# A change to a kernel

A Trainium2 kernel in raw Bass. Each change is traced through the code before it is run; then its result is given, and at the end why.

## The inputs

From the reference program:

~~~python
D_MODEL = 1024
BATCH = 1
SEQ = 256
DEPTH = 2
GRID_W = 64
CTX_LEN = 256
HEAD_DIM = 64
BLOCK = 128
WINDOW = 128
ROPE_BASE = 10000.0
NORM_EPS = 1e-6
NEG_INF = -1e30
N_BRANCH = 4
BRANCH_WIDTH = 256
RW_HEADS = 4
RW_WIDTH = RW_HEADS * HEAD_DIM
RW_DECAY_LORA = 64
RW_AAA_LORA = 64
RW_MV_LORA = 32
RW_GATE_LORA = 128
RW_GN_EPS = 64e-5
SW_HEADS = 4
SW_KV_HEADS = 2
MLA_HEADS = 4
MLA_NOPE = 64
MLA_ROPE = 32
MLA_V = 64
MLA_Q_RANK = 256
MLA_KV_RANK = 128
GA_HEADS = 4
GA_KV_HEADS = 2
D_FF = 3584
N_EXPERTS = 8
TOP_K = 2
D_FF_EXPERT = 3584
MOE_BLOCK = 128
IN_WIDTHS = (4 * RW_WIDTH,
             SW_HEADS * HEAD_DIM, SW_KV_HEADS * HEAD_DIM, SW_KV_HEADS * HEAD_DIM,
             MLA_Q_RANK, MLA_KV_RANK, MLA_ROPE,
             GA_HEADS * HEAD_DIM, GA_KV_HEADS * HEAD_DIM, GA_KV_HEADS * HEAD_DIM,
             N_BRANCH * D_MODEL)
kernel_name = 'hybrid_flow_backbone'
~~~

The reference program's inputs, by name, type and shape:

~~~text
x: float32 [1, 256, 1024]
c: float32 [1, 1024]
ctx: float32 [1, 256, 1024]
c_ctx: float32 [1024]
w_mod: float32 [2, 1024, 6144]
b_mod: float32 [2, 6144]
norm1: float32 [2, 1024]
norm2: float32 [2, 1024]
w_in: float32 [2, 1024, 6560]
w_branch: float32 [2, 4, 256, 1024]
w_out: float32 [2, 1024, 1024]
rw_mu: float32 [2, 2, 1024]
rw_w0: float32 [2, 2, 256]
rw_w1: float32 [2, 2, 256, 64]
rw_w2: float32 [2, 2, 64, 256]
rw_a0: float32 [2, 2, 256]
rw_a1: float32 [2, 2, 256, 64]
rw_a2: float32 [2, 2, 64, 256]
rw_v0: float32 [1, 256]
rw_v1: float32 [1, 256, 32]
rw_v2: float32 [1, 32, 256]
rw_g1: float32 [2, 256, 128]
rw_g2: float32 [2, 128, 256]
rw_k_k: float32 [2, 256]
rw_k_a: float32 [2, 256]
rw_r_k: float32 [2, 256]
rw_ln_w: float32 [2, 256]
rw_ln_b: float32 [2, 256]
sw_sink: float32 [2, 4]
mla_q_norm: float32 [2, 256]
mla_w_uq: float32 [2, 256, 384]
mla_kv_norm: float32 [2, 128]
mla_w_ukv: float32 [2, 128, 512]
ga_q_norm: float32 [2, 64]
ga_k_norm: float32 [2, 64]
ffn_w1: float32 [1, 1024, 3584]
ffn_w3: float32 [1, 1024, 3584]
ffn_w2: float32 [1, 3584, 1024]
moe_router: float32 [1, 1024, 8]
moe_w1: float32 [1, 8, 1024, 3584]
moe_w3: float32 [1, 8, 1024, 3584]
moe_w2: float32 [1, 8, 3584, 1024]
final_norm: float32 [1024]
~~~

## The kernel

This version passes the check below. Parts that the changes do not touch are left out, as marked.

~~~python
import numpy as np
import concourse.bass as bass
from concourse import mybir
from contextlib import ExitStack
P = 128
D = 1024
KD = D // P
CTX = 256
LAT = 256
TOK = CTX + LAT
DEPTH = 2
UW = 2048
UC = UW // KD
RING = 4
MOE_RING = 7
HALF = UW // 2
CH = 128
NCH = TOK // CH
HD = 64
EXPERTS = 8
FF = 3584
FT = FF // P
PAIRS = FF // UC
SLOTS = 128
MOE_UNITS = 3 * PAIRS
AHEAD = 3
SMALL = SLOTS // 2
BIG_PASSES = (1, 2)
# ... lines 29 to 35 stand in the diff
F32 = mybir.dt.float32
I32 = mybir.dt.int32
F32R = mybir.dt.float32r
VEC = {}
_n = 0
for _name, _w in (("c", 8), ("cc", 8), ("b_mod", 96), ("norm1", 16), ("norm2", 16), ("final", 8), ("mu", 32),
                  ("w0", 8), ("a0", 8), ("v0", 2), ("k_k", 4), ("k_a", 4), ("r_k", 4), ("ln_w", 4), ("ln_b", 4),
                  ("mla_q", 4), ("mla_kv", 2), ("ga_q", 2), ("ga_k", 2), ("sink", 8), ("eps", 1), ("eps_kk", 1),
                  ("eps_gn", 1)):
    VEC[_name] = _n
    _n += _w
NVEC = _n
SM = {}
_n = 0
for _name, _w in (("w1", 256), ("a1", 256), ("g1", 256), ("v1", 64), ("w2", 256), ("a2", 256), ("g2", 256),
                  ("v2", 256), ("uq", 768), ("ukv", 512)):
    SM[_name] = _n
    _n += _w
NSM = _n
CN = {}
_n = 0
for _name, _w in (("ones", 128), ("sel", 4), ("ident", 128), ("heads", 128), ("rot64", 128), ("rot96", 128), ("tri", 128),
                  ("cos64", 256), ("sin64", 256), ("cos96", 256), ("sin96", 256), ("band", 512),
                  ("strict0", 128), ("strict1", 128), ("incl0", 128), ("incl1", 128),
                  ("near0", 64), ("near1", 64), ("far0", 64), ("far1", 64), ("eye64", 64), ("iota", 256), ("lane8", 8), ("sel8", 8)):
    CN[_name] = _n
    _n += _w
NCN = _n
FIRST_CN = CN["heads"]
PROJ_UNITS, MERGE_UNITS, OUT_UNITS = 10, 20, 4
MIXER_UNITS = PROJ_UNITS + MERGE_UNITS + OUT_UNITS
FFN_IN_UNITS, FFN_OUT_UNITS = 2 * PAIRS, FT // 2
NORM_MOD_COUNT = 5
EARLY_RING = 4
DENSE_UNITS = EARLY_RING + 2 * (MOD_UNITS - 2 * D // UC) + 2 * D // UC - NORM_MOD_COUNT + 2 * MIXER_UNITS + FFN_IN_UNITS + FFN_OUT_UNITS
EARLY_MODS = 2 * D // UC
EARLY_ORDER = [m for pair in range(EARLY_MODS // 2) for m in (pair, EARLY_MODS // 2 + pair)]
NORM_MODS = ([(1, EARLY_MODS + n) for n in range(3)], [(1, EARLY_MODS + 3 + n) for n in range(2)])
NORM_MOD_TILES = ((0, 4, 16), (30, 34))
assert NORM_MOD_COUNT == sum(len(mods) for mods in NORM_MODS)
ATTENTION_MODS = ([(0, m) for m in range(EARLY_MODS, MOD_UNITS)] + [(1, m) for m in range(EARLY_MODS)],
                  [(1, m) for m in range(EARLY_MODS + NORM_MOD_COUNT, MOD_UNITS)])
ATTENTION_IN = [EARLY_RING + PROJ_UNITS]
ATTENTION_IN.append(ATTENTION_IN[0] + len(ATTENTION_MODS[0]) + MERGE_UNITS + OUT_UNITS + FFN_IN_UNITS + FFN_OUT_UNITS
                    + PROJ_UNITS)
MOD_AT = {(0, m): n for n, m in enumerate(EARLY_ORDER[:EARLY_RING])}
for _at, _mods in zip(ATTENTION_IN, ATTENTION_MODS):
    MOD_AT.update({lm: _at + n for n, lm in enumerate(_mods)})
LAYER_UNITS = tuple([at - PROJ_UNITS + u for u in range(PROJ_UNITS)] + [at + len(mods) + u for u in range(rest)]
                    for at, mods, rest in zip(ATTENTION_IN, ATTENTION_MODS,
                                              (MERGE_UNITS + OUT_UNITS + FFN_IN_UNITS + FFN_OUT_UNITS,
                                               MERGE_UNITS + OUT_UNITS)))
assert LAYER_UNITS[1][-1] == DENSE_UNITS - 1
HALVES = [(u, b) for units in LAYER_UNITS for u in units for b in range(2)]
LAYER_END = (2 * len(LAYER_UNITS[0]), len(HALVES))
LAYER_START = (0, LAYER_END[0])
ATT_AT, GATE_AT = 8, 2 * PROJ_UNITS
OUT_AT = GATE_AT + 2 * MERGE_UNITS
FFN_AT = 2 * MIXER_UNITS
DOWN_AT = FFN_AT + 2 * FFN_IN_UNITS
NORM_MOD_AT = DENSE_UNITS + EXPERTS * MOE_UNITS
EARLY_AT = NORM_MOD_AT + NORM_MOD_COUNT
ALL_UNITS = EARLY_AT + EARLY_MODS - EARLY_RING
assert MOE_UNITS % MOE_RING == 0 and MOE_UNITS % AHEAD == 0 and len(SPLIT) % AHEAD == 0
NT = 44
R_, K_, V_, Z_ = 8, 10, 12, 14
KK_, G_, KS_, TMP_ = 0, 2, 4, 6
TH_, AH_, GH_, VH_ = 16, 17, 18, 19
LW_, Q_, A_, KDIR_ = 20, 22, 24, 26
HATS_ = 28
Y_, VT_ = 18, 14
BK_, E0_, E1_, D8_, FG_, M_, AR2_ = 6, 20, 21, 23, 24, 36, 40
SPARE = {LW_: 4, Q_: 6, A_: 8, KDIR_: 10, TMP_: 12}
SWQ, SWK, SWV, CQ, CKV, KPE, GAQ, GAK, GAV = 8, 10, 11, 12, 14, 15, 16, 18, 19
# ... lines 110 to 130 left out
    def tick(self, sem, *step):
        by = 1 + self.left_out.pop(sem.name, 0)
        self.count[sem.name] = self.count.get(sem.name, 0) + by
        self.marks[step] = (sem.name, self.count[sem.name])
        return sem, by
# ... lines 136 to 143 left out
def backbone(nc, wstream, small, vecs, consts, router, xin, out, known):
# ... lines 145 to 147 left out
    with ctx:
# ... lines 149 to 152 left out
        ring = sb("ring", [P, RING, UW])
# ... lines 154 to 183 left out
        bank = [ctx.enter_context(nc.psum_tensor(f"bank{i}", [P, TOK], F32)) for i in range(8)]
# ... lines 185 to 195 left out
        tick = book.tick
# ... lines 197 to 263 left out
        def token_blocks(cols):
            return list(enumerate(range(cols.start, cols.stop, P)))
# ... lines 266 to 308 left out
        def norm_mods(part_):
            return list(enumerate(NORM_MODS[part_])), ((5, 6, 7), (1, 2))[part_]
# ... lines 311 to 314 left out
        def split_units(wide):
            return list(range(MOE_UNITS)) if wide else SPLIT
        def high_turn(q, wide):
            return split_units(wide).index(q)
        def split_here(q, wide):
            return q in split_units(wide)[AHEAD:]
        def high_before(q, wide):
            return split_units(wide)[high_turn(q, wide) - AHEAD]
        more_high = part("more_weights_high", [P, UW], tile_at(37))
        def moe_high(q):
            a = q % AHEAD
# ... lines 326 to 347 left out
        ys = part("y_rows_high", [P, D], tile_at(21))
        yl = part("y_rows_low", [P, D], tile_at(41))
        slot_gate = rs[:, 0:1]
        pm = T(23).rearrange("p (g t s) -> p g t s", g=2, t=2)
        ptg = part("slot_rows", [P, LAT], tile_at(24))
        e_products, e_scalars, e_vectors = sem("e_products"), sem("e_scalars"), sem("e_vectors")
        moe_used = sem("moe_used")
        half_out, half_added = sem("half_out"), sem("half_added")
        by_name.update({s.name: s for s in (e_products, e_scalars, e_vectors, moe_used)})
# ... lines 357 to 362 left out
        BOUNDARY = [("y kept", 0), ("y kept", 1), ("gathered low", 0), ("gathered low", 1)] + \
            [(name, q) for name in ("next high", "next low") for q in range(AHEAD - (name == "next low"))]
        def is_small(i):
            return not isinstance(i, int) or i not in BIG_PASSES
        def small_turn(i):
            return PAIRS * (i if isinstance(i, int) and i == 0 else i - len(BIG_PASSES))
# ... lines 369 to 379 left out
        def _(sp):
# ... lines 381 to 431 left out
            begun = SPLIT[AHEAD - 1] + 1
# ... lines 433 to 447 left out
        def _(pe):
# ... lines 449 to 508 left out
            def first_modulation():
                unread(30, 3, P)
                pe.wait_ge(*done("csil rest"))
# ... lines 512 to 1065 left out
            def merge(l):
# ... lines 1067 to 1120 left out
                if l:
                    pe.wait_ge(*done("logit rows kept"))
# ... lines 1123 to 1132 left out
            def dense_ffn(l):
                pe.wait_ge(*done("mod", *NORM_MODS[0][-1]))
                for p in range(PAIRS):
# ... lines 1136 to 1216 left out
            def scatter_rows(g):
                for c in range(2):
                    cols = slice((2 * g + c) * P, (2 * g + c + 1) * P)
                    mm(bank[g % 2][:, c * LAT:(c + 1) * LAT], ys[:, cols], ptg[:, :], True, False)
                    ins = mm(bank[g % 2][:, c * LAT:(c + 1) * LAT], yl[:, cols], ptg[:, :], False, True)
                return ins
            def expert_pass(i, wide_next=False):
# ... lines 1224 to 1226 left out
                def here(*step):
                    return in_pass(i, kind, *step)
                def before(*step):
                    return in_pass(i - 1, *step)
                def by_unit(q, factors, low_done):
                    low = moe_slot(q)[1]
                    if not wide and q in UNSPLIT:
# ... lines 1234 to 1263 left out
                def scatter_last(g):
                    if g < 2:
                        pe.wait_ge(*before("y kept", g))
# ... lines 1267 to 1270 left out
                for p in range(PAIRS):
                    for b in range(2):
# ... lines 1273 to 1280 left out
                        by_unit(q, [(bank[3 + p % 2][:], (xh[:, 4 * b + k, :], xl[:, 4 * b + k, :]),
                                     slice(k * TOK, (k + 1) * TOK), b == 0 and k == 0, b == 1 and k == 3)
                                    for k in range(4)],
                                None if not wide and q in UNSPLIT else
                                here("low", q) if high_turn(q, wide) >= AHEAD - 1 else
# ... lines 1286 to 1288 left out
                    if wide and p or p == PAIRS - 1:
# ... lines 1290 to 1305 left out
                for b in range(2):
                    pe.wait_ge(*(here("added", 3) if b else here("gates kept")))
                    gather_tokens(b, slots_next).then_inc(*tick(e_products, kind, "gathered", b))
                for q in range(PAIRS):
                    if q == 0:
                        pe.wait_ge(*here("hidden low", PAIRS - 5))
                    if q >= PAIRS - 4:
                        pe.wait_ge(*here("hidden low", q))
                    by_unit(2 * PAIRS + q,
                            [(bank[6 + n][:], (gh[:, 2 * q + c, :], gl[:, 2 * q + c, :]),
                              slice(c * D + n * 512, c * D + n * 512 + 512), q == 0 and c == 0, q == PAIRS - 1 and c == 1)
                             for c in range(2) for n in range(2)],
                            None if not wide and 2 * PAIRS + q in UNSPLIT else here("low", 2 * PAIRS + q))
                    if q == LAST_TURN:
                        turn_hidden(PAIRS - 1)
# ... lines 1321 to 1330 left out
            for b in range(2):
                for t in range(2):
                    pe.wait_ge(*done("tokens kept", 2 * t + b))
# ... lines 1334 to 1343 left out
            for g in range(4):
                if g >= 2:
                    pe.wait_ge(*done("last added", g - 2))
                else:
                    pe.wait_ge(*in_pass(again + (EXPERTS - 1), "y kept", g))
# ... lines 1349 to 1355 left out
        def _(act):
# ... lines 1357 to 1370 left out
            def squares(tag, cols, after, b=0, first_weights=None, begin=KD):
# ... lines 1372 to 1382 left out
                if tag == ("n2", 1):
                    act.wait_ge(*done("logit rows"))
                    f(T(ROWS)[:, 0:LAT], bank[5][:, 0:LAT], ACT.Copy).then_inc(*tick(scalars, "logit rows kept"))
# ... lines 1386 to 1459 left out
            def first_high(q):
                act.wait_ge(moe_loaded[SPLIT[q]], 16)
                f(moe_high(q), moe_slot(SPLIT[q])[0], ACT.Copy).then_inc(*tick(scalars, "first high", q))
# ... lines 1463 to 1769 left out
                            act.wait_ge(*done("used", at + DOWN_AT + k - 4))
                            hidden_high(k)
            for i in (0, 2, 1, 3):
                act.wait_ge(*done("tokens turned", i))
                f(ftm[:, i // 2, i % 2 * 512:i % 2 * 512 + 512], bank[TURN_BANK[i]][:], ACT.Copy)\
                    .then_inc(*tick(scalars, "tokens kept", i))
            first_high(AHEAD - 1)
            def expert_pass(i, wide_next=False):
                wide = not is_small(i)
                kind = "wide" if wide else "small"
                to = slice(0, SLOTS if wide else SMALL)
                book.again(e_scalars)
                def here(*step):
                    return in_pass(i, kind, *step)
                def before(*step):
                    return in_pass(i - 1, *step)
                def keep(o, src, after, *name):
                    act.wait_ge(*here(*after))
                    f(o, src, ACT.Copy).then_inc(*tick(e_scalars, kind, *name))
                def high(q):
                    if not split_here(q, wide):
                        book.leave_out(e_scalars)
                        return
                    act.wait_ge(moe_loaded[q % MOE_RING], i * (16 * MOE_UNITS // MOE_RING) + 16 * (q // MOE_RING + 1))
                    act.wait_ge(*here("spent", high_before(q, wide)))
                    f(moe_high(high_turn(q, wide)), moe_slot(q)[0], ACT.Copy).then_inc(*tick(e_scalars, kind, "high", q))
                def next_high(q):
                    u = split_units(wide_next)[q]
                    act.wait_ge(moe_loaded[u], (i + 1) * (16 * MOE_UNITS // MOE_RING) + 16)
                    act.wait_ge(*here("spent", split_units(wide)[q - AHEAD]))
                    f(moe_high(q), moe_slot(u)[0], ACT.Copy).then_inc(*tick(e_scalars, kind, "next high", q))
                def keep_hidden(p):
                    keep(gh[:, 2 * p:2 * p + 2, to],
                         bank[5 - 3 * (p % 2)][:, 0:LAT].rearrange("p (k t) -> p k t", k=2)[:, :, to], ("hidden turned", p),
                         "hidden kept", p)
                def gate(p):
                    act.wait_ge(*here("spent", 2 * p + 1))
                    if p >= 2:
                        act.wait_ge(*here("hidden", p - 2))
                    f(gact[:, p % 2, :], bank[3 + p % 2][:, 0:UC], ACT.Silu).then_inc(*tick(e_scalars, kind, "silu", p))
                def second_half(p):
                    act.wait_ge(*here("spent", 2 * p + 1))
                    if p >= 2:
                        act.wait_ge(*here("hidden", p - 2))
                    f(halves_of[p % 2], bank[3 + p % 2][SMALL:SLOTS, :], ACT.Copy).then_inc(half_out, 1)
                def small_gate(p):
                    act.wait_ge(half_added, small_turn(i) + (p + 1))
                    f(gact[to, p % 2, :], halves_of[p % 2][:, 0:UC], ACT.Silu).then_inc(*tick(e_scalars, kind, "silu", p))
                f(es[:, 2:3], V("eps"), ACT.Silu)
                for p in range(PAIRS):
                    high(2 * p + AHEAD)
                    if wide:
                        gate(p)
                    else:
                        if p >= 2:
                            keep_hidden(p - 2)
                        second_half(p)
                    high(2 * p + AHEAD + 1)
                    if not wide:
                        small_gate(p)
                    if wide and p or p == PAIRS - 1:
                        keep_hidden(p - 1)
                    if p == 5:
                        act.wait_ge(*here("gates turned"))
                        f(slot_gate, bank[0][:, LAT:LAT + 1], ACT.Copy)
                        keep(ptg[:, :], bank[0][:, 0:LAT], ("gates turned",), "gates kept")
                for b in range(2):
                    slots_next = SLOTS if wide_next else SMALL
                    act.wait_ge(*here("spent", 2 * PAIRS - 1))
                    keep(xh[:, 4 * b:4 * b + 4, 0:slots_next],
                         bank[b][:, 0:4 * slots_next].rearrange("p (k t) -> p k t", k=4), ("gathered", b),
                         "gathered kept", b)
                for q in range(2 * PAIRS + AHEAD, MOE_UNITS):
                    high(q)
# ... lines 1844 to 1850 stand in the diff
                            f(ys[:, n * 512:(n + 1) * 512], bank[6 + n][:], ACT.Copy, scale=slot_gate)\
                                .then_inc(*tick(e_scalars, kind, "y high", n))
                    next_high(q)
                act.wait_ge(*here("next high", AHEAD - 1))
                f(es[:, 3:4], V("eps"), ACT.Copy)
                pass_end(e_scalars, kind)
            for b in range(2):
                act.wait_ge(*done("first gathered", b))
                f(xh[:, 4 * b:4 * b + 4, 0:SMALL], bank[b][:, 0:4 * SMALL].rearrange("p (k t) -> p k t", k=4), ACT.Copy)\
                    .then_inc(*tick(scalars, "first kept", b))
            own()
            act.sem_inc(e_scalars, per_pass(e_scalars))
            act.wait_ge(*done("top two"))
            f(topd[:], topd[:], ACT.Exp).then_inc(*tick(scalars, "top exp"))
            for i in range(BIG_PASSES[-1] + 1):
                expert_pass(i, i + 1 in BIG_PASSES)
            with act.Fori(BIG_PASSES[-1] + 1, EXPERTS) as i:
                expert_pass(i)
            act.wait_ge(*done("over"))
            again = act.value_load(over_i[0:1, 0:1], min_val=0, max_val=AGAIN)
            with act.If(again > 0):
                with act.Fori(0, again) as j:
                    expert_pass(j + EXPERTS)
            squares(("final",), slice(CTX, TOK), (1, 2), 2)
        @block.vector
        def _(dve):
            vx = nc.vector
            def own():
                dve.wait_ge(vectors, book.reached(vectors))
            def step(ins, *name):
                ins.then_inc(*tick(vectors, *name))
            fresh = [0]
            def chain(ins):
                fresh[0] += 1
                ins.then_inc(*tick(vectors, "chain", fresh[0]))
                own()
            def gains(l, which, pair=None):
                first, count = (0, KD) if pair is None else (2 * pair, 2)
                dve.wait_ge(*done("mod", l, (MOD_UNITS - 1 if which else EARLY_MODS - 1) if pair is None else
                                  EARLY_MODS // 2 + pair))
                sc = modT[:, l, 24 * which + 8 + first:24 * which + 8 + first + count, :]
                g = V(("norm1", "norm2")[which], KD * l + first, count).unsqueeze(2).to_broadcast([P, count, 2])
                step(vx.scalar_tensor_tensor(gain[:, l, which, first:first + count], sc, 1.0, g, ALU.add, ALU.mult),
                     "gains", l, which, first // 2)
                if pair is None:
                    for other in range(1, KD // 2):
                        book.same(("gains", l, which, 0), ("gains", l, which, other))
            def diagonal(tag, cols):
                n = len(token_blocks(cols))
                dve.wait_ge(*done("root", tag))
                chain(vx.reciprocal(token_root[:, 0:n], token_root[:, 0:n]))
                step(vx.tensor_tensor(T(NR[tag[0]])[:, cols].rearrange("p (t j) -> p t j", t=n),
                                      C("ident").unsqueeze(1).to_broadcast([P, n, P]),
                                      token_root[:, 0:n].unsqueeze(2).to_broadcast([P, n, P]), ALU.mult), "diagonal", tag)
            def logits():
                dve.wait_ge(*done("logits"))
                for t in range(2):
                    ins = vx.scalar_tensor_tensor(logit[:, t, :], bank[7][:, t * EXPERTS:(t + 1) * EXPERTS],
                                                  token_root[:, t:t + 1], shift_logit[:], ALU.mult, ALU.add)
                chain(ins)
            def pick_largest(n):
                pick = (pick1, pick2)[n]
                chain(vx.reduce_max(top[:, n, :], logit[:], AX.X))
                chain(vx.tensor_tensor(pick[:], logit[:], top[:, n, :].unsqueeze(2).to_broadcast([P, 2, 8]), ALU.is_equal))
            def count_equal(n):
                pick = (pick1, pick2)[n]
                for t in range(2):
                    ins = vx.tensor_tensor_scan(scan8[:, t, :], C("ones", 8), pick[:, t, :], 0.0, ALU.mult, ALU.add)
                chain(ins)
            def keep_first(n):
                pick = (pick1, pick2)[n]
                chain(vx.scalar_tensor_tensor(pick[:], scan8[:], 1.5, pick[:], ALU.is_lt, ALU.mult))
            def route_beside(k):
# ... lines 1924 to 1933 left out
                if k == 5:
                    step(vx.tensor_tensor(picked[:], pick1[:], pick2[:], ALU.add), "picks")
                    step(vx.tensor_tensor(topd[:], top[:, 1, :], top[:, 0, :], ALU.subtract), "top two")
# ... lines 1937 to 1986 left out
            def scale_x(tag, cols, l=None, stage=None):
                if tag == ("n2", 1):
                    vx.memset(pass_rank[:], -1.0)
                    vx.memset(pass_gate[:], 0.0)
                    vx.memset(ys[:, :].bitcast(F32), 0.0)
# ... lines 1992 to 2005 left out
            def weights_low(upto):
                while split[0] < upto:
# ... lines 2008 to 2011 left out
                    step(vx.tensor_tensor(ring_low[:, u % RING, cols], ring[:, u % RING, cols],
                                          wh[:, j % 4, :].bitcast(F32), ALU.subtract), "weights low", j)
            def h_low(stage, l, k, cols):
                high, low = h_parts[stage]
                dve.wait_ge(*done("h high", stage, l, k))
                step(vx.tensor_tensor(low[:, k, cols], hT[:, k, cols], high[:, k, cols].bitcast(F32), ALU.subtract),
# ... lines 2018 to 2078 left out
            def values(l, j):
                if l == 0:
                    step(vx.tensor_copy(vfirst[:, j, :], T(V_ + j)), "v", l, j)
                else:
                    dve.wait_ge(*done("v gate", l, j))
                    chain(vx.tensor_tensor(vfirst[:, j, :], vfirst[:, j, :], T(V_ + j), ALU.subtract))
# ... lines 2085 to 2097 left out
            def centred_sums(l, d, j):
# ... lines 2099 to 2101 left out
                chain(vx.tensor_tensor(q, q, half[:, d, j, :].unsqueeze(2).to_broadcast([P, NCH, CH]), ALU.subtract))
                step(vx.tensor_tensor(w, s, w, ALU.subtract), "sums", l, d, j)
# ... lines 2104 to 2357 left out
            def rest(q, turn=None):
                raw, low = moe_slot(q)
                return vx.tensor_tensor(low, raw, moe_high(q if turn is None else turn).bitcast(F32), ALU.subtract)
# ... lines 2361 to 2379 left out
            def merge(l):
                cols = slice(lo(l), TOK)
                at = LAYER_START[l]
                for y in range(KD):
                    weights_low(at + GATE_AT + y // 2 + 4)
                    dve.wait_ge(*done("y high", l, y))
                    step(vx.tensor_tensor(y_low[:, y, cols], T(y)[:, cols], y_high[y // 4][:, y % 4, cols].bitcast(F32),
                                          ALU.subtract), "y low", l, y)
                def m_low_part(k):
                    dve.wait_ge(*done("m high", l, k))
                    step(vx.tensor_tensor(m_low[:, k, cols], T(MT + k)[:, cols], m_high[:, k, cols].bitcast(F32),
                                          ALU.subtract), "m low", l, k)
# ... lines 2392 to 2411 left out
                for t in range(KD):
# ... lines 2413 to 2418 left out
                    if l and t == 3:
                        vx.memset(yl[:, :].bitcast(F32), 0.0)
                    if l and t in (1, 2, 4, 5):
                        pair = {1: 0, 2: 2, 4: 4, 5: 6}[t]
                        vx.memset(acc[:, pair:pair + 2, :], 0.0)
                    if t >= 2:
                        add_square(("n2", l), t - 1, cols)
                    weights_low(min(at + OUT_AT + t + 5, at + OUT_AT + KD))
                    if l and t == KD - 2:
                        dve.wait_ge(*done("first high", 0))
                        rest(0)
                    if l == 0 and t >= KD // 2:
                        weights_low(at + FFN_AT + t - KD // 2 + 1)
            step(vx.memset(csil[:, :, 2:32], 0.0), "csil rest")
            dve.wait_ge(vec_loaded, 16)
            for l in range(DEPTH):
                if l:
                    gains(l, 0)
                shift_weights(l)
                if l == 0:
                    first_scale()
                else:
                    scale_x(("n1", l), slice(0, TOK), l, "rwkv")
                features(l)
                scans(l)
                head_norm(l)
                attention_prep(l)
                attention(l)
                gains(l, 1)
                if l:
                    scaled_router()
                merge(l)
                scale_x(("n2", l), slice(lo(l), TOK), l, None if l else "ffn")
                if l == 0:
                    at = LAYER_START[l]
                    weights_low(at + FFN_AT + 4)
                    def hidden_low(k):
                        dve.wait_ge(*done("hidden high", l, k))
                        step(vx.tensor_tensor(hid_low[:, k, :], T(k), hid_high[:, k % 4, :].bitcast(F32), ALU.subtract),
                             "hidden low", l, k)
                    for t in range(FT):
                        if t % 2 == 0:
                            weights_low(at + FFN_AT + 2 * t + 6)
                        dve.wait_ge(*done("silu", l, t))
                        dve.wait_ge(*done("w3", l, t))
                        step(vx.tensor_tensor(T(t), T(28 + t % 2), bank[4 + t % 4][:], ALU.mult), "hidden", l, t)
                        weights_low(at + FFN_AT + (2 * t + 7 if t % 2 == 0 else 2 * t + 6))
                        if t >= FT - 4:
                            hidden_low(t - FT + 4)
                    for k in range(FT):
                        weights_low(at + DOWN_AT + k + 1)
                        if k >= 4:
                            hidden_low(k)
                    for t in range(KD):
                        dve.wait_ge(*done("down product", l, t))
                        residual(l, 2, t, bank[t])
                        if t >= 2:
                            add_square(("n1", 1), t - 1, slice(0, TOK))
                    weights_low(LAYER_START[1] + 2)
            def slot_parts(wide):
                return [(slice(0, SLOTS), C("iota", SLOTS))] if wide else \
                    [(slice(a, a + SMALL), C("iota", SMALL)) for a in (0, SMALL)]
            def pick_tokens(e, wide):
                for t in range(2):
                    for at, numbers in slot_parts(wide):
                        ins = vx.tensor_scalar(pm[:, 0, t, at], numbers, pass_rank[:, t, bass.ds(e, 1)], None,
                                               ALU.is_equal)
                return ins
            dve.wait_ge(*done("ranks"))
            chain(vx.tensor_tensor(rank8[:], bank[6][:, 0:16].rearrange("p (t e) -> p t e", t=2), picked[:], ALU.mult))
            chain(vx.tensor_scalar(rank8[:], rank8[:], 1.0, None, ALU.subtract))
            chain(vx.tensor_copy(pass_rank[:, :, 0:1], rank8[:, :, 0:1]))
            step(pick_tokens(0, False), "first picked")
            vx.memset(ptg[:, :].bitcast(F32), 0.0)
            for q in range(1, AHEAD - 1):
                dve.wait_ge(*done("first high", q))
                rest(q)
            for b in range(2):
                dve.wait_ge(*done("first kept", b))
                step(vx.tensor_tensor(xh[:, 4 * b:4 * b + 4, SMALL:SLOTS],
                                      bank[b][:, 0:4 * SMALL].rearrange("p (k t) -> p k t", k=4),
                                      xh[:, 4 * b:4 * b + 4, 0:SMALL].bitcast(F32), ALU.subtract), "first low", b)
            own()
            dve.wait_ge(*done("first high", AHEAD - 1))
            dve.sem_inc(e_vectors, per_pass(e_vectors))
            dve.wait_ge(*done("top exp"))
            chain(vx.tensor_scalar(top[:, 0, :], topd[:], 1.0, None, ALU.add))
            chain(vx.reciprocal(top[:, 0, :], top[:, 0, :]))
            chain(vx.tensor_tensor(top[:, 1, :], topd[:], top[:, 0, :], ALU.mult))
            chain(vx.tensor_tensor(gate8[:], pick1[:], top[:, 0, :].unsqueeze(2).to_broadcast([P, 2, 8]), ALU.mult))
            chain(vx.tensor_tensor(scan8[:], pick2[:], top[:, 1, :].unsqueeze(2).to_broadcast([P, 2, 8]), ALU.mult))
            chain(vx.tensor_tensor(gate8[:], gate8[:], scan8[:], ALU.add))
            chain(vx.tensor_copy(pass_gate[:, :, 0:1], gate8[:, :, 0:1]))
            step(vx.tensor_copy(count8[:], bank[6][:, 16:24]), "counts")
            dve.wait_ge(*done("counts"))
            def by_rows_of(v, n):
                return v.unsqueeze(1).to_broadcast([P, n, EXPERTS])
            def by_columns_of(v, n):
                return v.unsqueeze(2).to_broadcast([P, n, EXPERTS])
            def order_experts():
                vx.memset(over_f[:], 0.0)
                chain(vx.scalar_tensor_tensor(left8[:], count8[:], 8.0, C("lane8", 8), ALU.mult, ALU.subtract))
                chain(vx.tensor_scalar(left8[:, 0:1], left8[:, 0:1], 16.0 * TOK, None, ALU.add))
                chain(vx.tensor_tensor(over8[:], by_rows_of(left8[:], 8), by_columns_of(left8[:], 8), ALU.is_gt))
                chain(vx.reduce_sum(place8[:], over8[:], AX.X))
            def rooms():
                chain(vx.tensor_scalar(room8[:], place8[:], BIG_PASSES[0] - 0.5, float(SLOTS - SMALL), ALU.is_gt, ALU.mult))
                chain(vx.scalar_tensor_tensor(room8[:], place8[:], BIG_PASSES[-1] + 0.5, room8[:], ALU.is_lt, ALU.mult))
                chain(vx.tensor_tensor(left8[:], count8[:], room8[:], ALU.subtract))
                chain(vx.tensor_scalar(more8[:], left8[:], SMALL + 0.5, None, ALU.is_gt))
                for n in (2, 3):
                    chain(vx.scalar_tensor_tensor(more8[:], left8[:], n * SMALL + 0.5, more8[:], ALU.is_gt, ALU.add))
            def turns():
                chain(vx.tensor_tensor_scan(until8[:], C("ones", 8), more8[:], 0.0, ALU.mult, ALU.add))
                chain(vx.tensor_tensor(since8[:], until8[:], more8[:], ALU.subtract))
                chain(vx.tensor_copy(over_f[:, 0:1], until8[:, 7:8]))
                chain(vx.scalar_tensor_tensor(room8[:], since8[:], -float(SMALL), room8[:], ALU.mult, ALU.add))
                chain(vx.tensor_scalar(room8[:], room8[:], float(SMALL), None, ALU.add))
            def choose():
                n, m = EXPERTS - 1, AGAIN + 1
                chain(vx.tensor_tensor(chosen[:, 0:n, :], by_rows_of(place8[:], n), by_columns_of(C("iota", n, 1), n),
                                       ALU.is_equal))
                chain(vx.tensor_tensor(chosen[:, n:n + m, :], by_rows_of(until8[:], m), by_columns_of(C("iota", m), m),
                                       ALU.is_gt))
                chain(vx.tensor_tensor(chosen_of[:, n:n + m, :], by_rows_of(since8[:], m), by_columns_of(C("iota", m), m),
                                       ALU.is_le))
                chain(vx.tensor_tensor(chosen[:, n:n + m, :], chosen[:, n:n + m, :], chosen_of[:, n:n + m, :], ALU.mult))
            def tables(t):
                for table, column in ((rank8, pass_rank), (gate8, pass_gate)):
                    chain(vx.tensor_tensor(chosen_of[:], chosen[:], by_rows_of(table[:, t, :], PASSES), ALU.mult))
                    chain(vx.reduce_sum(column[:, t, 1:PASSES + 1], chosen_of[:], AX.X))
            def shifts():
                n, m = EXPERTS - 1, AGAIN + 1
                chain(vx.tensor_tensor(chosen_of[:, n:n + m, :], chosen[:, n:n + m, :], by_rows_of(room8[:], m), ALU.mult))
                chain(vx.reduce_sum(shift_of[:], chosen_of[:, n:n + m, :], AX.X))
                chain(vx.scalar_tensor_tensor(shift_of[:], C("iota", m), float(SMALL), shift_of[:], ALU.mult, ALU.add))
                for t in range(2):
                    chain(vx.tensor_tensor(pass_rank[:, t, EXPERTS:PASSES + 1], pass_rank[:, t, EXPERTS:PASSES + 1],
                                           shift_of[:], ALU.subtract))
            def experts_of():
                chain(vx.tensor_tensor(chosen_of[:], chosen[:], by_rows_of(C("lane8", 8), PASSES), ALU.mult))
                chain(vx.reduce_sum(over_f[:, 2:PASSES + 2], chosen_of[:], AX.X))
                step(vx.tensor_copy(over_i[:], over_f[:]), "over")
            beside = (order_experts, rooms, turns, choose, lambda: tables(0), lambda: tables(1), shifts, experts_of)
            def add_rows(g):
                rows_of = acc[:, 2 * g:2 * g + 2, :]
                return vx.tensor_tensor(rows_of, rows_of, bank[g % 2][:].rearrange("p (c t) -> p c t", c=2), ALU.add)
            def pick_gates(i):
                for t in range(2):
                    for at, numbers in slot_parts(not is_small(i)):
                        ins = vx.tensor_scalar(pm[:, 1, t, at], numbers, pass_rank[:, t, bass.ds(i, 1)],
                                               pass_gate[:, t, bass.ds(i, 1)], ALU.is_equal, ALU.mult)
                return ins
            def expert_pass(i, wide_next=False):
# ... lines 2573 to 2576 left out
                book.again(e_vectors)
                def here(*step):
                    return in_pass(i, kind, *step)
                def before(*step):
                    return in_pass(i - 1, *step)
                def low(q):
                    if not split_here(q, wide):
                        book.leave_out(e_vectors)
                        return
                    dve.wait_ge(*here("high", q))
                    rest(q, high_turn(q, wide)).then_inc(*tick(e_vectors, kind, "low", q))
                def add_last(g):
                    dve.wait_ge(*here("scattered", g))
                    add_rows(g).then_inc(*tick(e_vectors, kind, "added", g))
                def hidden_low(p):
                    dve.wait_ge(*here("hidden kept", p))
                    to = slice(0, SLOTS if wide else SMALL)
                    rest_of = gl[:, 2 * p:2 * p + 2, :] if wide else gh[:, 2 * p:2 * p + 2, SMALL:SLOTS]
                    vx.tensor_tensor(rest_of, bank[5 - 3 * (p % 2)][:, 0:LAT].rearrange("p (k t) -> p k t", k=2)[:, :, to],
                                     gh[:, 2 * p:2 * p + 2, to].bitcast(F32), ALU.subtract)\
                        .then_inc(*tick(e_vectors, kind, "hidden low", p))
                def hidden(p):
                    dve.wait_ge(*here("silu", p))
                    if p >= 2:
                        dve.wait_ge(*here("hidden turned", p - 2))
                    vx.tensor_tensor(ghid[:, p % 2, :], gact[:, p % 2, :], bank[3 + p % 2][:, UC:2 * UC], ALU.mult)\
                        .then_inc(*tick(e_vectors, kind, "hidden", p))
                def add_half(p):
                    dve.wait_ge(half_out, small_turn(i) + (p + 1))
                    vx.tensor_tensor(halves_of[p % 2], halves_of[p % 2], bank[3 + p % 2][0:SMALL, :], ALU.add)\
                        .then_inc(half_added, 1)
                def small_hidden(p):
                    dve.wait_ge(*here("silu", p))
                    if p >= 2:
                        dve.wait_ge(*here("hidden turned", p - 2))
                    vx.tensor_tensor(ghid[0:SMALL, p % 2, :], gact[0:SMALL, p % 2, :], halves_of[p % 2][:, UC:2 * UC],
                                     ALU.mult).then_inc(*tick(e_vectors, kind, "hidden", p))
                dve.wait_ge(*before("next high", AHEAD - 1))
                if not wide:
                    vx.memset(ghid[SMALL:SLOTS, :, :], 0.0)
                head = split_units(wide)[AHEAD - 1]
                rest(head, AHEAD - 1).then_inc(*tick(e_vectors, kind, "low", head))
                for p in range(PAIRS):
                    low(2 * p + AHEAD)
                    if wide:
                        hidden(p)
                    else:
                        if p >= 2:
                            hidden_low(p - 2)
                        add_half(p)
                    low(2 * p + AHEAD + 1)
                    if not wide:
                        small_hidden(p)
                    if wide and p or p == PAIRS - 1:
                        hidden_low(p - 1)
                    if p in (1, 3):
                        add_last(p - 1)
                        add_last(p)
                    if p == 2:
                        pick_gates(i).then_inc(*tick(e_vectors, kind, "gates picked"))
                    if first and p < len(beside):
                        beside[p]()
                    if p == 9:
                        dve.wait_ge(*here("gates turned"))
                        pick_tokens(i + 1, wide_next).then_inc(*tick(e_vectors, kind, "tokens picked"))
                for b in range(2):
                    dve.wait_ge(*here("gathered kept", b))
                    dve.wait_ge(*here("hidden", PAIRS - 1))
                    rest_of = xl[:, 4 * b:4 * b + 4, :] if wide_next else xh[:, 4 * b:4 * b + 4, SMALL:SLOTS]
                    vx.tensor_tensor(rest_of, bank[b][:, 0:4 * slots_next].rearrange("p (k t) -> p k t", k=4),
                                     xh[:, 4 * b:4 * b + 4, 0:slots_next].bitcast(F32), ALU.subtract)\
                        .then_inc(*tick(e_vectors, kind, "gathered low", b))
                for q in range(2 * PAIRS + AHEAD, MOE_UNITS):
                    low(q)
                    if q == 2 * PAIRS + AHEAD + LAST_TURN:
                        hidden_low(PAIRS - 1)
# ... lines 2653 to 2664 stand in the diff
            for i in range(BIG_PASSES[-1] + 1):
                expert_pass(i, i + 1 in BIG_PASSES)
            with dve.Fori(BIG_PASSES[-1] + 1, EXPERTS) as i:
                expert_pass(i)
            again = dve.value_load(over_i[0:1, 0:1], min_val=0, max_val=AGAIN)
            with dve.If(again > 0):
                with dve.Fori(0, again) as j:
                    expert_pass(j + EXPERTS)
            for g in range(4):
                dve.wait_ge(*done("last scattered", g))
                step(add_rows(g), "last added", g)
                own()
                for t in (2 * g, 2 * g + 1):
                    residual(1, 2, t, acc_tokens(t))
            lat = slice(CTX, TOK)
            diagonal(("final",), lat)
            dve.wait_ge(*done("root spread", ("final",)))
            for k in range(KD):
                step(vx.scalar_tensor_tensor(hT[:, k, lat], xT[:, k, lat], V("final", k), bank[2][:, lat],
                                             ALU.mult, ALU.mult), "final", k)
    return {**book.marks, **book.known_next}
def layouts(x, ctx, c, c_ctx, w_mod, b_mod, norm1, norm2, w_in, w_branch, w_out, rw_mu, rw_w0, rw_w1, rw_w2,
            rw_a0, rw_a1, rw_a2, rw_v0, rw_v1, rw_v2, rw_g1, rw_g2, rw_k_k, rw_k_a, rw_r_k, rw_ln_w, rw_ln_b,
            sw_sink, mla_q_norm, mla_w_uq, mla_kv_norm, mla_w_ukv, ga_q_norm, ga_k_norm, ffn_w1, ffn_w3, ffn_w2,
            moe_router, moe_w1, moe_w3, moe_w2, final_norm):
    stream = np.zeros((ALL_UNITS, P, UW), np.float32)
    n = 0
    def put(tiles):
        nonlocal n
        k, _, w = tiles.shape
        for b in range(2):
            stream[n].reshape(P, 2, KD, P)[:, b, :k, :max(0, min(P, w - b * P))] = tiles[:, :, b * P:b * P + P].transpose(1, 0, 2)
        n += 1
    def side_by_side(tiles):
        nonlocal n
        stream[n].reshape(P, KD, UC)[:] = tiles.transpose(1, 0, 2)
        n += 1
    def by_columns(m, c0=0, c1=None):
        t = m.reshape(-1, P, m.shape[1])
        for a in range(c0, m.shape[1] if c1 is None else c1, UC):
            put(t[:, :, a:a + UC])
    def swap_heads(cols):
        return np.concatenate([np.arange(HD) + cols + HD * h for h in (0, 2, 1, 3)])
    def projections(l):
        w = w_in[l]
        t = w.reshape(KD, P, -1)
        for i in IN_ORDER[::2]:
            put(t[:, :, i * P:i * P + UC])
        put(t[:, :, 1536:1792])
        put(np.concatenate([t[:, :, 1792:1920], np.zeros((KD, P, HD), np.float32), t[:, :, 1920:1952]], 2))
        put(t[:, :, swap_heads(1952)])
        put(np.concatenate([t[:, :, 2208:2336], t[:, :, 1280:1408]], 2))
        put(t[:, :, swap_heads(1024)])
        side_by_side(np.concatenate([t[:, :, 2336:2464], t[:, :, 1408:1536]], 2))
    def merge(l):
        gates = w_in[l].reshape(KD, P, -1)[:, :, 2464:]
        wb = w_branch[l].reshape(KD, P, D)
        for cp in range(4):
            for i in range(4):
                put(gates[:, :, i * D + cp * UC:i * D + (cp + 1) * UC])
            put(wb[:, :, cp * UC:(cp + 1) * UC])
        by_columns(w_out[l])
    def by_rows(m):
        nonlocal n
        for a in range(0, m.shape[0], 2 * P):
            stream[n].reshape(P, 2, D)[:] = m[a:a + 2 * P].reshape(2, P, D).transpose(1, 0, 2)
            n += 1
    def modulation(l, m):
        side_by_side(w_mod[l].reshape(KD, P, 6 * D)[:, :, m * UC:(m + 1) * UC])
    for m in EARLY_ORDER[:EARLY_RING]:
        modulation(0, m)
    projections(0)
    for lm in ATTENTION_MODS[0]:
# ... lines 2738 to 2749 left out
    for i in range(EXPERTS):
        wide = e[i, :2 * PAIRS].reshape(PAIRS, 2, P, KD // 2, 2, UC)
        for n, m in enumerate((moe_w1, moe_w3)):
            wide[:, :, :, :, n] = m[0, i].reshape(2, KD // 2, P, PAIRS, UC).transpose(3, 0, 2, 1, 4)
        e[i, 2 * PAIRS:].reshape(PAIRS, P, 2, D)[:] = moe_w2[0, i].reshape(PAIRS, 2, P, D).transpose(0, 2, 1, 3)
# ... lines 2755 to 2859 left out
~~~

## The check

Each version is built for the chip and then run in the instruction-level simulator with its race detector on. The run must end, and the outputs must be finite and agree with the reference within bounds. A version can fail by a data race, a semaphore race, a deadlock, NaN or inf, wrong values, a read of memory that it has not written, or a refusal by the build. The simulator fills memory that was never written with NaN and refuses most reads of bytes that still belong to an earlier tile.

## Change 1, to the kernel above

~~~diff
--- before.py
+++ after.py
@@ -29,7 +29,7 @@
 LAST_TURN = 2
 AGAIN = 5
 PASSES = EXPERTS + AGAIN
-UNSPLIT = [2] + list(range(7, 2 * PAIRS, 4)) + [33, 38]
+UNSPLIT = list(range(1, 2 * PAIRS - 2, 4)) + [31, 37]
 SPLIT = [q for q in range(MOE_UNITS) if q not in UNSPLIT]
 MOD_UNITS = 6 * D // UC
 NEG = -1e30
@@ -1844,7 +1844,7 @@
                     if q == 2 * PAIRS + AHEAD + LAST_TURN:
                         keep_hidden(PAIRS - 1)
                 for q in range(AHEAD):
-                    if q == AHEAD - 1:
+                    if q == 1:
                         act.wait_ge(*here("gates kept"))
                         act.wait_ge(*here("spent", MOE_UNITS - 1))
                         for n in range(2):
@@ -2653,12 +2653,13 @@
                 for q in range(AHEAD - 1):
                     dve.wait_ge(*here("next high", q))
                     rest(split_units(wide_next)[q], q).then_inc(*tick(e_vectors, kind, "next low", q))
-                for n in range(2):
-                    dve.wait_ge(*here("y high", n))
-                    half_of = slice(n * 512, (n + 1) * 512)
-                    vx.scalar_tensor_tensor(yl[:, half_of], bank[6 + n][:], slot_gate,
-                                            ys[:, half_of].bitcast(F32), ALU.mult, ALU.subtract)\
-                        .then_inc(*tick(e_vectors, kind, "y kept", n))
+                    if q == 0:
+                        for n in range(2):
+                            dve.wait_ge(*here("y high", n))
+                            half_of = slice(n * 512, (n + 1) * 512)
+                            vx.scalar_tensor_tensor(yl[:, half_of], bank[6 + n][:], slot_gate,
+                                                    ys[:, half_of].bitcast(F32), ALU.mult, ALU.subtract)\
+                                .then_inc(*tick(e_vectors, kind, "y kept", n))
                 dve.wait_ge(*here("y kept", 1))
                 vx.memset(mx[:, 3:4], 0.0)
                 pass_end(e_vectors, kind)
~~~

### Trace

1. Hunks, in order.
 - Constants: `UNSPLIT` changes, and with it `SPLIT`, many narrow-pass turn numbers, `moe_high` slots, the `moe_loaded[...]` index in `first_high`, and the "high"/"low" ticks.
 - Scalar queue: the "y high" block over banks 6 and 7 moves from before `next_high(2)` to before `next_high(1)`.
 - Vector queue: the "y kept" block (banks 6 and 7, `ys`, `yl`, `slot_gate`) moves from after both "next low" steps to between them.

2. Sizes. FT = 28, UC = 256, `PAIRS` = 14, `MOE_UNITS` = 42. The old list is 2, 7, 11, 15, 19, 23, 27, 33, 38, nine units. The new one is 1, 5, 9, 13, 17, 21, 25, 31, 37, also nine. `len(SPLIT)` is 33 both times, so `len(SPLIT) % AHEAD == 0` holds. `SPLIT` formerly began 0, 1, 3, 4. It now begins 0, 2, 3, 4, 6, 7, 8, 10. `begun = SPLIT[AHEAD - 1] + 1` stays 4.

3. Do the turns in a narrow pass still run without a cycle? `high(q)` waits for `spent` of `high_before(q)`.
 - First trip: `high(3)` is left out, since turn 2 is below AHEAD. `high(4)` has turn 3 and waits for unit 0.
 - p = 1: unit 5 is left out; unit 6, turn 4, waits for unit 2.
 - p = 12: unit 27 follows 23, 24, 26 and waits for unit 23.
 - Last: 39, 40 and 41 wait for 36, 38 and 39, since 37 is left out.
 Each awaited unit is earlier than the one prepared, so the ring advances.

4. Unit 33 is now split. Does that block `keep_hidden(PAIRS - 1)`, which follows `high(33)`? Its predecessor is 29 (the sequence is 29, 30, 32, 33). PE turns the last hidden tiles after unit 30, and later waits for `hidden low` 13 only at q = 13. Unit 29 is spent before all of that. Vector's `low(33)` waits only for that high. No cycle arises here.

5. The moved y block on Scalar: it waits for "gates kept" and `spent` 41, writes `ys` in two halves, then does `next_high(1)`, whose own need is `spent` 40. `next_high(0)` needs `spent` 39. Unit 41 needs no boundary high to be spent, so the earlier wait for 41 costs time only.

6. The moved y block on Vector: "next low" 0 waits for "next high" 0; both "y high" waits come next, and Scalar issues these just after "next high" 0. Then "next low" 1 waits for "next high" 1, issued after the y block. The two queues agree in order. Each wait on "y high" n precedes the read of `ys` and of bank 6 + n, so Scalar's read of the bank is complete. The scalar `slot_gate` was written well before by Scalar, and the wait on a later Scalar tick covers it. `yl` is written in SBUF from one PSUM input and one SBUF input, as before. The tick totals per pass are unchanged; the internals of `BOUNDARY` bookkeeping are left out.

7. Boundary between passes: `next_high(q)` takes `u = split_units(wide_next)[q]`, and Vector uses `rest(split_units(wide_next)[q], q)`. For a narrow successor q = 1 gives unit 2 in slot 1 on both queues. In the pass, `head` is `SPLIT[2]` = 3 with turn 2. Those agree.

8. Does the start of the first pass agree as well? Scalar's line is `act.wait_ge(moe_loaded[SPLIT[q]], 16)` and then `f(moe_high(q), moe_slot(SPLIT[q])[0], ACT.Copy)`. For q = 0, 1, 2 it handles units 0, 2, 3 and slots 0, 1, 2. Vector's lines are `for q in range(1, AHEAD - 1): dve.wait_ge(*done("first high", q)); rest(q)`. That is one trip, q = 1, with `turn` None. `rest(1)` takes `raw, low = moe_slot(1)` and `moe_high(1)`. In the old list `SPLIT[1]` was 1 and these matched. Now `moe_high(1)` holds the rounded unit 2 while raw and low belong to unit 1.

9. Who orders the read of raw unit 1 after its load? Step 8's wait reaches Scalar's "first high" 1, which rests on `moe_loaded[2]`. "First high" 0 rests on `moe_loaded[0]`. Neither includes `moe_loaded[1]`. Other printed Vector waits at this point, among them "ranks", "first high" 0 and "first kept", do not name that load. The Trainium skill's DMA page says completion is not FIFO per issuing engine: a later k = 1 DMA's semaphore says nothing about an earlier k = 16 DMA's other 15 engines. The arrival of unit 2 is not taken here as proof for unit 1. The vector subtraction reads slot 1 with no printed wait that names its DMA write. Any wait hidden in the omitted PE or SP lines is not assumed.

10. What happens to unit 2's low part in pass 0? Vector's `rest(0)` made unit 0, `rest(1)` writes unit 1's low, and the head step makes unit 3's. `low(q)` is not called for unit 2: its calls begin at `2 * p + AHEAD` = 3. Unit 2 is split, so PE's `by_unit` is given a low-done mark and uses a low part that nothing wrote for this unit. Its bytes are stale or unwritten; the layout is left out. Pass 0 would therefore also multiply wrong corrections, a second consequence of the same mismatch, met later. Wide passes use 0, 1, 2 and do not suffer.

11. Weighing: the moved y blocks close on their waits. The changed list breaks the initial `rest(q)`, which treats turn and unit as the same number. The earliest fault is the Vector `rest(1)` on unit 1's raw slot, with no printed wait that names its load. The missing low part of unit 2 follows in the first expert pass and would give wrong values or NaN if the race were not reported. The forecast is a data race.

Verdict before the run: it fails with a data race (chance of passing: 4 in 100).

### Result

The version read memory that it had not written, or went out of bounds.

~~~text
RuntimeError: Attempt to read data for sbuf tensor ring (id: 6) accessed memory that's potentially conflicting with
  - weights_low_51 (line 285, 
~~~

## Trying a fix

Steps 8 to 10 found the likely fault: the first `rest(q)` equates turn 1 with unit 1. The refused read is of `ring`, likely raw unit 1; `weights_low_51` (line 285) is the conflicting name. The cut message omits the reader. `rest(0)` stays right, as `SPLIT[0]` is 0.

~~~diff
--- before.py
+++ after.py
@@ -2493,5 +2493,5 @@
             for q in range(1, AHEAD - 1):
                 dve.wait_ge(*done("first high", q))
-                rest(q)
+                rest(SPLIT[q], q)
             for b in range(2):
                 dve.wait_ge(*done("first kept", b))
~~~

`rest(SPLIT[1], 1)` subtracts `moe_high(1)` from raw unit 2, whose load precedes "first high" 1 through `moe_loaded[2]`, and supplies unit 2's missing low part. Unit 1 is no longer read there. No tick or count changes. The new risk is that slot 2's low bytes, placed by left-out lines, are still in use this early, or that a left-out line holds the same turn-for-unit slip. The printed orders otherwise close, so a pass is more likely. Chance of passing: 76 in 100.

The patched version passed the check.

The run confirms that the index mismatch was the fault, and that no other fault stops the check; the patched version was not run on a chip. The patch cures it and gives up no part of the change. It adds no wait. The patch removes the Vector read of raw unit 1 and supplies unit 2's low part at once.

## Why change 1 failed

The deciding rule comes from the check: it refuses most reads of bytes that still belong to an earlier tile. Before the change `SPLIT` began 0, 1, so turn and unit were the same number in the start-up loop, and `rest(q)` was right by that coincidence. After it, `rest(1)` read raw unit 1 and left unit 2's low part unmade. The refused read is PE's later read of raw unit 1 through `ring`, after `rest(1)` wrote unit 1's low part over it through `weights_low`; the lines that place the slots are left out. A chip would be harmed too: by the code, unit 2's low part does not hold its own remainder in pass 0.

The trace in hindsight. Step 8 found the faulty line and step 10 one of its effects. The errors are in the ranking. Steps 9 and 11 took the missing `moe_loaded[1]` wait for a race, although they had only the printed waits to go on. The forecast of a data race in step 11 named the wrong class: the run reported a refused read and no race. Step 10 said "stale or unwritten", but step 11 turned this into "wrong values or NaN" and put it second. The check refuses most reads of bytes that still belong to an earlier tile, before any value is compared, so the reported class was a strong candidate. The patched version no longer reads unit 1 in that loop.

Step 3 also miscounts the end. The narrow list ends 35, 36, 38, 39, 40, 41, so units 39, 40 and 41 wait for 35, 36 and 38, not 36, 38 and 39. Its conclusion that no cycle arises is unaffected.

To carry over. When a list that maps turns to units changes, check every call that passes a turn where a unit is expected, start-up loops included, since they may agree only while the list's first entries equal their indices. If a part is then left unwritten, weigh the refusal of a stale read before wrong values.
